# A change to a kernel

A Trainium2 kernel in Tile for eight cores. Each change is traced through the code before it is run; then its result is given, and at the end why.

## The inputs

From the reference program:

~~~python
D_MODEL = 2048
BATCH = 1
SEQ = 128
DEPTH = 1
DEC_BATCH = 1
DEC_SEQ = 512
PAST_LEN = 256
GRID_W = 64
N_HEADS_A = 8
HEAD_K = 128
HEAD_V = 128
WIDTH_A = N_HEADS_A * HEAD_V
N_GROUPS_B = 8
GROUP_C = 128
WIDTH_B = N_GROUPS_B * GROUP_C
MIX_WIDTH = WIDTH_A + WIDTH_B
SGU_CHUNK = 128
DELTA_CHUNK = 64
SHORT_CONV = 5
FFN_CONV = 3
D_FF = 5632
N_MOD = 6
EPS = 1e-6
QK_WIDTH = N_HEADS_A * HEAD_K
QKV_WIDTH = 2 * QK_WIDTH + WIDTH_A
IN_OFFSETS = (QKV_WIDTH, QKV_WIDTH + WIDTH_A, QKV_WIDTH + WIDTH_A + 2 * N_HEADS_A,
              QKV_WIDTH + WIDTH_A + 4 * N_HEADS_A, QKV_WIDTH + WIDTH_A + 4 * N_HEADS_A + WIDTH_B)
P_IN = QKV_WIDTH + WIDTH_A + 4 * N_HEADS_A + 2 * WIDTH_B
kernel_name = "hybrid_gdn_gmlp_flow_step"
_first_inputs = setup_float32
_narrow_inputs = setup_float32
~~~

The reference program's inputs, by name, type and shape, before any split over the cores:

~~~text
x_prompt: bfloat16 [1, 128, 2048]
x_sample: bfloat16 [1, 512, 2048]
state_fwd: bfloat16 [1, 1, 8, 128, 128]
state_bwd: bfloat16 [1, 1, 8, 128, 128]
c: bfloat16 [1, 2048]
c_ctx: bfloat16 [2048]
w_ada: bfloat16 [1, 2048, 12288]
b_ada: bfloat16 [1, 12288]
norm1_w: bfloat16 [1, 2048]
w_in: bfloat16 [1, 2048, 6176]
conv_a_w: bfloat16 [1, 1, 5, 3072]
a_log: bfloat16 [1, 2, 8]
dt_bias: bfloat16 [1, 2, 8]
gdn_norm_w: bfloat16 [1, 128]
sgu_norm_w: bfloat16 [1, 1024]
sgu_w: bfloat16 [1, 8, 128, 128]
sgu_b: bfloat16 [1, 8, 128]
w_out: bfloat16 [1, 2048, 2048]
norm2_w: bfloat16 [1, 2048]
w_up: bfloat16 [1, 2048, 11264]
ffn_conv_w: bfloat16 [1, 3, 3, 11264]
ffn_conv_b: bfloat16 [1, 11264]
w_down: bfloat16 [1, 5632, 2048]
final_norm_w: bfloat16 [2048]
~~~

## The kernel

This version passes the check below. Parts that the changes do not touch are left out, as marked.

~~~python
from collections import deque
import ml_dtypes
import numpy as np
import concourse.bass as bass
from concourse import mybir
F32 = mybir.dt.float32
BF = mybir.dt.bfloat16
A = mybir.AluOpType
AF = mybir.ActivationFunctionType
AX = mybir.AxisListType.X
SP = {mybir.EngineType.SP}
ALLC = ("core_a", "core_b", "hbm")
GROUPS = [list(range(8))]
D = 2048
KT = 16
EPS = 1e-6
FF = 704
LEVELS = (1, 2, 4, 8, 16, 32, 64)
FILL = (3, 3, 4, 4, 4, 4, 4)
def input_shard_spec():
    return {
        "c": (None, ALLC),
        "c_ctx": (ALLC,),
        "w_ada": (None, ALLC, None),
        "state_fwd": (None, None, ALLC, None, None),
        "state_bwd": (None, None, ALLC, None, None),
        "a_log": (None, None, ALLC),
        "dt_bias": (None, None, ALLC),
        "sgu_norm_w": (None, ALLC),
        "sgu_w": (None, ALLC, None, None),
        "sgu_b": (None, ALLC, None),
        "w_down": (None, ALLC, None),
        "norm2_w": (None, ALLC),
        "final_norm_w": (ALLC,),
    }
def _consts():
    n = np.arange(128)
    p, f = n[:, None], n[None, :]
    ident = (p == f).astype(np.float32)
    cum = np.stack([(p <= f), (p >= f)], 1).astype(np.float32)
    big = np.float32(1e30)
# ... lines 42 to 50 left out
    mk = []
    for m in LEVELS:
        full = (p // (2 * m) == f // (2 * m)) & ((p // m) % 2 == 0) & ((f // m) % 2 == 1)
        odd = full.reshape(128, 64 // m, 2, m)[:, :, 1].reshape(128, 64)
# ... lines 55 to 57 left out
    mk = np.stack(mk, 1).astype(np.float32)
    ca = np.concatenate([ident, np.ones((128, 128), np.float32)], 1)
    cb = np.concatenate([cum.reshape(128, -1), neg.reshape(128, -1), mk.reshape(128, -1)], 1)
    return ca.astype(ml_dtypes.bfloat16), cb.astype(ml_dtypes.bfloat16)
def kernel(tc, ins, outs):
    nc = tc.nc
    te, ve, se, po, sy = nc.tensor, nc.vector, nc.scalar, nc.gpsimd, nc.sync
    def exchange(out, src, stream=None, **pat):
        with tc.collective(replica_groups=GROUPS, shared_outs=[out], sems=1, stream=stream) as cc:
            (recv,) = cc.sems
            inc = cc.remote_dma_broadcast_einops(out, src, remote_sem=recv, **pat)
            cc.wait_inc(recv, inc, acquire=[out])
    def gather(out, src, pattern="R p f -> S p R f", stream=None):
        exchange(out, src, stream, repeat=pattern)
    def alltoall(out, src, pattern="R p S f -> S p R f", stream=None):
        exchange(out, src, stream, rearrange=pattern)
    pid = nc.partition_id()
    ca_np, cb_np = _consts()
    ca_d = nc.inline_tensor(ca_np, name="csta")
# ... lines 77 to 83 left out
    def at(kb, shape, dt, name, bufs=1):
        return bg.tile(shape, dt, name=name, offset=int(kb * 1024), bufs=bufs)
    def bank(tag="f", dt=F32):
        return psp.tile([128, 512 if dt == F32 else 1024], dt, name="ps_" + tag, tag=tag)
    ca = per.tile([128, 256], BF, name="ca")
    sy.dma_start(out=ca[:], in_=ca_d[:, :])
    ident, ones = ca[:, 0:128], ca[:, 128:256]
    stA, stB, stC, stD = (per.tile([128, 128], BF, name="st" + n) for n in "ABCD")
    for st_ in (stB, stA, stD, stC):
        ve.memset(st_[:], 0.0)
    def rows(ap):
        return ap.rearrange("(a p) -> a p", p=128)
    se.dma_start(out=stB[0:2, :], in_=rows(ins["c_ctx"][:]))
    se.dma_start(out=stB[2:4, :], in_=rows(ins["c"][0, :]))
    se.dma_start(out=stA[0:96, :], in_=rows(ins["b_ada"][0, :]))
    se.dma_start(out=stA[96:112, :], in_=rows(ins["norm1_w"][0, :]))
    se.dma_start(out=stA[112:114, :], in_=rows(ins["norm2_w"][0, :]))
    se.dma_start(out=stA[114:116, :], in_=rows(ins["final_norm_w"][:]))
# ... lines 102 to 106 left out
    wab = per.tile([128, KT, 32], BF, name="wab")
    NCB = 256 + 512 + 7 * 128
    cb = per.tile([128, NCB], BF, name="cb")
# ... lines 110 to 112 left out
    adb = per.tile([128, 2, 2], BF, name="adb")
# ... lines 114 to 116 left out
    st0 = per.tile([128, 2, 128], BF, name="st0")
    sguw = per.tile([128, 128], BF, name="sguw")
    sgub = per.tile([1, 128], BF, name="sgub")
    snw = per.tile([128, 128], BF, name="snw")
    xo = per.tile([128, 5, 256], BF, name="xo")
    ada2 = [at(56 + 8 * q, [128, 2, 2048], BF, f"ada2_{q}") for q in range(4)]
    wo = at(100, [128, KT, 256], BF, "wo")
    def load_x(i):
        sy.dma_start(out=xt[i][:], in_=ins["x_prompt"][0] if i == 0 else ins["x_sample"][0, (i - 1) * 128 : i * 128, :])
    def load_w(dst, col):
        sy.dma_start(out=dst, in_=w_in[:, :, bass.ds(col + pid * 128, 128)])
    mhalf = per.tile([128, 1], F32, name="mhalf")
    po.memset(mhalf[:], -0.5)
    epst = per.tile([128, 1], F32, name="epst")
    po.memset(epst[:], EPS)
    def rsqrt(out, src):
        return po.tensor_tensor(out, src, mhalf[0 : out.shape[0], :].to_broadcast([out.shape[0], out.shape[-1]]), op=A.pow)
    def rsqrt_act(out, src, scale):
        return se.activation(out, src, AF.Abs_reciprocal_sqrt, scale=scale, bias=epst[0 : out.shape[0], :])
    with tc.manual_schedule(engines=SP):
        for i in range(4):
# ... lines 138 to 141 left out
    pB = bank("f", BF)
    te.transpose(pB[:, 0:128], stB[:], ident)
    csil = per.tile([128, 2, 2], BF, name="csil")
    se.activation(csil[:].rearrange("p k v -> p v k"), pB[:, 0:4].rearrange("p (v k) -> p v k", v=2), AF.Silu)
    pA = bank("f", BF)
    te.transpose(pA[:, 0:128], stA[:], ident)
    colA = per.tile([128, 128], F32, name="colA")
    mods = per.tile([128, 96, 2], F32, name="mods")
    def ada_mm(wtile, lo, n, pm):
        for t in range(n):
            for k in range(2):
                te.matmul(
                    pm[:, (lo + t) * 2 : (lo + t) * 2 + 2],
                    lhsT=wtile[:, k, t * 128 : (t + 1) * 128],
                    rhs=csil[:, k, :],
                    start=k == 0,
                    stop=k == 1,
                )
    def mod_sum(lo, n, rec):
        o = mods[:, lo : lo + n].rearrange("p t v -> p (t v)")
        ve.tensor_reduce(o, rec.rearrange("p r f -> p f r"), axis=AX, op=A.add)
        ve.tensor_tensor(
            mods[:, lo : lo + n],
            mods[:, lo : lo + n],
            colA[:, lo : lo + n].unsqueeze(2).to_broadcast([128, n, 2]),
            op=A.add,
        )
    ssx = per.tile([128, 6], F32, name="ssx")
    rsx = per.tile([128, 6], F32, name="rsx")
    hT = at(0, [128, KT, 640], BF, "hT")
    hflat = hT[:].rearrange("p k t -> p (k t)")
    def ss_act(i, a, b, c):
        se.activation(hflat[:, i * D + a : i * D + b], xt[i][:, a:b], AF.Square, accum_out=ssx[:, c : c + 1])
    def ss_dve(i, a, b, c):
        ve.scalar_tensor_tensor(
            hflat[:, i * D + a : i * D + b], xt[i][:, a:b], 1.0, xt[i][:, a:b], A.mult, A.mult, accum_out=ssx[:, c : c + 1]
        )
    def rstd_x(i):
        ve.tensor_scalar(rsx[:, i : i + 1], ssx[:, i : i + 1], 1.0 / D, EPS, A.mult, A.add)
        rsqrt(rsx[:, i : i + 1], rsx[:, i : i + 1])
    def scale_x(i):
        ve.tensor_scalar(xt[i][:], xt[i][:], rsx[:, i : i + 1], None, A.mult)
    first = per.tile([1, 1], BF, name="first")
    first_f = per.tile([1, 1], F32, name="first_f")
    a1 = per.tile([128, 16, 2], F32, name="a1")
# ... lines 187 to 189 left out
    with tc.manual_schedule(engines={mybir.EngineType.DVE, mybir.EngineType.Activation}):
        ve.tensor_copy(first[:], ca[0:1, bass.ds(pid, 1)])
        ss_act(0, 0, D, 0)
        ss_dve(1, 0, D, 1)
# ... lines 194 to 273 left out
    CH = (1, 4, 2, 3, 0)
    GR = ((0, 2), (2, 4), (4, 5))
# ... lines 276 to 279 left out
    ZT = []
# ... lines 281 to 291 left out
    XX = at(47.5, [128, 5, 2, 256], BF, "XX")
# ... lines 293 to 295 left out
    def small(name, dt=F32, shape=(128, 5, 2)):
        return per.tile(list(shape), dt, name=name)
    zm = per.tile([128, 7, 2, 128], BF, name="zm")
    wabs = per.tile([128, KT, 4], BF, name="wabs")
    abt = per.tile([128, 5, 4], F32, name="abt")
# ... lines 301 to 306 left out
    E = per.tile([128, 5, 4, 128], BF, name="E")
    colB = per.tile([128, 16], F32, name="colB")
    gnw = per.tile([128, 1], F32, name="gnw")
# ... lines 310 to 318 left out
    ja = per.tile([128, 128], BF, name="ja")
    jk = per.tile([128, 128], BF, name="jk")
    colC = per.tile([128, 110], F32, name="colC")
    i32 = per.tile([128, 32], BF, name="i32")
    m2 = per.tile([128, 128], F32, name="m2")
    mo = per.tile([128, 4, 2, 2], F32, name="mo")
    a2 = per.tile([128, 2, 2], F32, name="a2")
    sg = per.tile([128, 5, 128], BF, name="sg")
    gsv = at(149, [128, 5, 128], BF, "gsv")
    uT = at(150.25, [128, 640], BF, "uT")
    sst = per.tile([128, 5], F32, name="sst")
    rsv = per.tile([128, 5], F32, name="rsv")
    ssr = per.tile([128, 8, 5], F32, name="ssr")
    swT = per.tile([128, 128], BF, name="swT")
    obT = per.tile([128, 640], BF, name="obT")
    svn = at(152.75, [128, 5, 128], BF, "svn")
    idf = per.tile([128, 128], F32, name="idf")
    sso = per.tile([128, 5], F32, name="sso")
    rso = per.tile([128, 5], F32, name="rso")
    oaS = [per.tile([128, n], BF, name=f"oaS{n}") for n in (384, 256)]
    og = per.tile([128, 5, 128], BF, name="og")
    Sb = per.tile([128, 2, 4, 128], BF, name="Sb")
    sto = per.tile([128, 2, 128], BF, name="sto")
    xoT = at(42.25, [128, 2, 640], BF, "xoT")
    nth = [0]
    def scratch():
        nth[0] += 1
        return at(44 + nth[0] % 3, [128, 256], F32, f"th{nth[0]}")
    def silu2(dst, src, n):
        for a in range(0, n, 256):
            b = min(n, a + 256)
            th = scratch()
            se.activation(th[:, 0 : b - a], src[:, a:b], AF.Tanh, scale=0.5)
            ve.scalar_tensor_tensor(dst[:, a:b], th[:, 0 : b - a], 1.0, src[:, a:b], A.add, A.mult)
    fills = deque()
    def fill(n):
        while n > 0 and fills:
            fills.popleft()()
            n -= 1
    def fill_project(w, evac_s, evac_p):
        box = {}
        def sample(k):
            if k == 0:
                box["s"] = bank("f")
            for kk in (k, k + 1):
                te.matmul(
                    box["s"][:], lhsT=w[:, kk, :], rhs=hT[:, kk, 128:640], start=kk == 0, stop=kk == KT - 1
                )
            if k == KT - 2:
                evac_s(box["s"][:])
        def prompt(k):
            if k == 0:
                box["p"] = bank("f")
            for kk in range(k, k + 8):
                te.matmul(
                    box["p"][:, 0:128], lhsT=w[:, kk, :], rhs=hT[:, kk, 0:128], start=kk == 0, stop=kk == KT - 1
                )
            if k == KT - 8:
                evac_p(box["p"][:, 0:128])
        fills.extend([lambda k=k: sample(k) for k in range(0, KT, 2)])
        fills.extend([lambda k=k: prompt(k) for k in range(0, KT, 8)])
    def fill_tokmajor(w, evac):
        box = {}
        def piece(i, k):
# ... lines 383 to 392 left out
            if k == 8 and i == 0:
                evac(slice(0, 1), p[:, 0:128])
        fills.extend([lambda i=i, k=k: piece(i, k) for i in (1, 2, 3, 4, 0) for k in (0, 8)])
    def conv_in(j):
        fill_project(
            wq[:, j],
            lambda p: se.copy(xpad[:, j, 134:646], p),
            lambda p: ve.tensor_copy(xpad[:, j, 2:130], p),
        )
    def conv5(dst, i, j):
        off = 0 if i == 0 else 132 + (i - 1) * 128
        for s in range(5):
            te.matmul(
                dst, lhsT=xpad[:, j, off + s : off + s + 128], rhs=dconv[:, j * 5 + s, :], start=s == 0, stop=s == 4
            )
    def cols(ap, m, par):
        return ap.rearrange("p (b t m) -> p b t m", t=2, m=m)[:, :, par, :]
    def cols2(ap, m, par):
        return ap.rearrange("p d (b t m) -> p d b t m", t=2, m=m)[:, :, :, par, :]
    def compact(ap, m):
        return ap.rearrange("p d (b m) -> p d b m", m=m)
    def ATt(i, d):
        return E[:, i, 2 * d, :]
    def XT(i, d):
        return XX[:, CH.index(i), d, (1 - d) * 128 : (1 - d) * 128 + 128]
    ET = mybir.EngineType
    ordered = tc.manual_schedule(engines={ET.PE, ET.DVE, ET.Activation})
    ordered.__enter__()
    ve.tensor_copy(
        wabs[:], wab[:].rearrange("p k (q h) -> p k q h", h=8)[:, :, :, bass.ds(pid, 1)].rearrange("p k q h -> p k (q h)")
    )
    ve.tensor_copy(zm[:], zmask.unsqueeze(2).to_broadcast([128, 7, 2, 128]))
    conv_in(1)
    fill(99)
    pab = bank("g")
    for i in range(5):
# ... lines 429 to 436 left out
    pB2 = bank("g", BF)
    te.transpose(pB2[:, 0:128], stD[:], ident)
    ve.tensor_copy(abt[:].rearrange("p c q -> p (c q)"), pab[:, 0:20])
    ve.tensor_tensor(spt[:], abt[:, :, 0:2], adb[:, 1, :].unsqueeze(1).to_broadcast([128, 5, 2]), op=A.add)
    ve.tensor_scalar(srel[:], spt[:], 0.0, None, A.max)
    ve.scalar_tensor_tensor(sneg[:], srel[:], -2.0, spt[:], A.mult, A.add)
    se.activation(ealog[:], adb[:, 0, :], AF.Exp)
    se.activation(ebe[:], abt[:, :, 2:4], AF.Exp, scale=-1.0)
    se.activation(sneg[:], sneg[:], AF.Exp)
    ve.tensor_scalar(ebe[:], ebe[:], 1.0, None, A.add)
    ve.reciprocal(beta[:], ebe[:])
    se.activation(sneg[:], sneg[:], AF.Ln, bias=1.0)
    se.activation(lnb[:], ebe[:], AF.Ln)
    ve.tensor_copy(colB[:], pB2[:, 0:16])
    ve.tensor_tensor(spt[:], srel[:], sneg[:], op=A.add)
    ve.scalar_tensor_tensor(glog[:], spt[:], -1.0, ealog[:].unsqueeze(1).to_broadcast([128, 5, 2]), A.mult, A.mult)
    ve.tensor_copy(ghl[:, 0], glog[:])
    ve.tensor_tensor(ghl[:, 1], glog[:], ghl[:, 0], op=A.subtract)
    ve.tensor_tensor(
        dconv[:],
        ident.unsqueeze(1).to_broadcast([128, 15, 128]),
        colB[:, 0:15].unsqueeze(2).to_broadcast([128, 15, 128]),
        op=A.mult,
    )
    ve.tensor_scalar(gnw[:], colB[:, 15:16], 0.5, None, A.mult)
    conv_in(0)
    fill(99)
    pg = bank("g")
    for d in range(2):
        for h in range(2):
            te.matmul(pg[:, d * 5 : d * 5 + 5], lhsT=cum[:, d, :], rhs=ghl[:, h, :, d], start=h == 0, stop=h == 1)
    for h in range(2):
        te.matmul(pg[:, 10:20], lhsT=ones, rhs=ghl[:, h].rearrange("p c d -> p (c d)"), start=h == 0, stop=h == 1)
    ve.tensor_copy(gc[:].rearrange("p c d -> p d c"), pg[:, 0:10].rearrange("p (d c) -> p d c", d=2))
    ve.tensor_scalar(ngc[:], gc[:], -1.0, None, A.mult)
# ... lines 472 to 480 left out
    def conv_kq(c):
        i = CH[c]
        pc = bank("g")
        conv5(pc[:, 0:128], i, 0)
        conv5(pc[:, 128:256], i, 1)
        silu2(kq[:, i, :], pc, 256)
    def decays(c):
        i = CH[c]
        pE = bank("f")
        te.matmul(pE[:], lhsT=ident, rhs=negm, start=True, stop=False)
        for d in range(2):
            for h in range(2):
                te.matmul(
                    pE[:, d * 256 : d * 256 + 256],
                    lhsT=ghl[:, h, i, d : d + 1].to_broadcast([128, 128]),
                    rhs=cum[:, d, :].unsqueeze(1).to_broadcast([128, 2, 128]),
                    start=False,
                    stop=h == 1 and d == 1,
                )
        for d in range(2):
            se.activation(E[:, i, 2 * d, :], pE[:, d * 256 : d * 256 + 128], AF.Exp, bias=ngc[:, i, d : d + 1])
            se.activation(
                E[:, i, 2 * d + 1, :],
                pE[:, d * 256 + 128 : d * 256 + 256],
                AF.Exp,
                bias=lnb[:, i, d : d + 1],
                scale=-1.0,
            )
    def norm_a(g):
        lo, hi = GR[g]
        for c in range(lo, hi):
            i = CH[c]
            se.activation(ja[:], kq[:, i, 0:128], AF.Square, accum_out=ssq[:, c, 0:1])
            ve.scalar_tensor_tensor(
                jk[:], kq[:, i, 128:256], 1.0, kq[:, i, 128:256], A.mult, A.mult, accum_out=ssq[:, c, 1:2]
            )
        rg = rqk[:, lo:hi].rearrange("p c a -> p (c a)")
        ve.tensor_scalar(rg, ssq[:, lo:hi].rearrange("p c a -> p (c a)"), 4.0 * EPS, None, A.add)
        return rsqrt(rg, rg)
    def norm_b(g):
        for c in range(*GR[g]):
            i = CH[c]
            ve.tensor_scalar(kn[:, i, :], kq[:, i, 128:256], rqk[:, c, 1:2], None, A.mult)
            ve.tensor_scalar(qn[:, i, :], kq[:, i, 0:128], rqk[:, c, 0:1], 128.0**-0.5, A.mult, A.mult)
            pT = bank("g", BF)
            te.transpose(pT[:, 0:128], qn[:, i, :], ident)
            te.transpose(pT[:, 128:256], kn[:, i, :], ident)
            se.copy(kqT[:, i, :], pT[:, 0:256])
    def norm_c(g):
        for c in range(*GR[g]):
            i = CH[c]
            pG = bank("g")
            te.matmul(pG[:, 0:256], lhsT=kqT[:, i, 128:256], rhs=kqT[:, i, :], start=True, stop=True)
            Ei = E[:, i].rearrange("p (d f) t -> p d (f t)", f=2)
            ve.tensor_tensor(Ei, pG[:, 0:256].unsqueeze(1).to_broadcast([128, 2, 256]), Ei, op=A.mult)
    conv_in(2)
    def conv_v(cs):
        p = bank("f")
        for n, i in enumerate(cs):
            conv5(p[:, n * 128 : (n + 1) * 128], i, 2)
        silu2(vv[:, cs[0] : cs[-1] + 1].rearrange("p c e -> p (c e)"), p, 128 * len(cs))
    fills.extend([lambda: conv_v((1, 2)), lambda: conv_v((3, 4)), lambda: conv_v((0,))])
    box2 = {}
    def ada_piece(q, h):
        if q == 0 and h == 0:
            box2["pm"] = bank("f")
        for t in range(8 * h, 8 * h + 8):
            for k in range(2):
                o = (q * 16 + t) * 2
                te.matmul(
                    box2["pm"][:, o : o + 2],
                    lhsT=ada2[q][:, k, t * 128 : (t + 1) * 128],
                    rhs=csil[:, k, :],
                    start=k == 0,
                    stop=k == 1,
                )
        if q == 3 and h == 1:
            ve.tensor_copy(m2[:], box2["pm"][:, 0:128])
    fills.extend([lambda q=q, h=h: ada_piece(q, h) for q in range(4) for h in range(2)])
    conv_kq(0)
    conv_kq(1)
    norm_a(0)
    conv_kq(2)
    conv_kq(3)
    decays(0)
    norm_a(1)
    conv_kq(4)
    decays(1)
    norm_b(0)
    last_rqk = norm_a(2)
    fill(1)
    decays(2)
    norm_c(0)
    norm_b(1)
    fill(1)
    decays(3)
    norm_c(1)
    norm_b(2)
    fill(1)
    decays(4)
    fill(1)
    norm_c(2)
    kdec = at(136, [128, 5, 2, 128], BF, "kdec")
    qdec = at(138.5, [128, 5, 2, 128], BF, "qdec")
    qdT = at(141, [128, 5, 2, 128], BF, "qdT")
    nwT = at(143.5, [128, 5, 2, 128], BF, "nwT")
    with tc.issue_after(last_rqk.ins):
        for i in CH[:4]:
            for d in range(2):
                po.tensor_scalar(kbg[:, i, d, :], kn[:, i, :], beg[:, i, d : d + 1], 0.0, A.mult, A.add)
    def operands():
        for i in CH:
            for d in range(2):
                po.tensor_scalar(vb[:, i, d, :], vv[:, i, :], beta[:, i, d : d + 1], 0.0, A.mult, A.add)
                po.tensor_scalar(kdec[:, i, d, :], kn[:, i, :], kdx[:, i, d : d + 1], 0.0, A.mult, A.add)
        for i in CH[:4]:
            for d in range(2):
                po.tensor_scalar(qdec[:, i, d, :], qn[:, i, :], egc[:, i, d : d + 1], 0.0, A.mult, A.add)
    def modulation():
        box2["mr2"] = at(26, [128, 8, 128], F32, "mr2")
        gather(box2["mr2"][:], m2[:])
        wup = box2["wup"] = at(56, [128, KT, 1408], BF, "wup")
        wup_src = ins["w_up"][0].rearrange("(t p) n -> p t n", p=128)
        for h in range(2):
            base = h * 5632
            sy.dma_start(out=wup[:, :, h * 640 : h * 640 + 640], in_=wup_src[:, :, bass.ds(base + pid * FF, 640)])
            sy.dma_start(
                out=wup[:, :, 1280 + h * 64 : 1344 + h * 64], in_=wup_src[:, :, bass.ds(base + 640 + pid * FF, 64)]
            )
    def ffn_conv_cols():
        pC_ = bank("g", BF)
        te.transpose(pC_[:, 0:128], stC[:], ident)
        ve.tensor_copy(colC[:], pC_[:, 0:110])
        for q in range(4):
            ve.tensor_copy(i32[32 * q : 32 * q + 32, :], ident[32 * q : 32 * q + 32, 32 * q : 32 * q + 32])
    fills.append(modulation)
    fills.append(operands)
    fills.append(ffn_conv_cols)
    def evac_g(sl, p):
        n = (sl.stop - sl.start) * 128
        silu2(sg[:, sl].rearrange("p c e -> p (c e)"), p, n)
    def evac_sv(sl, p):
        se.activation(gsv[:, sl].rearrange("p c e -> p (c e)"), p, AF.Gelu_apprx_tanh)
        for i in range(sl.start, sl.stop):
            se.activation(ja[:], gsv[:, i, :], AF.Square, accum_out=sst[:, i : i + 1])
    fill_tokmajor(wt[:, 1], evac_g)
    fill_tokmajor(wt[:, 0], evac_sv)
    def after_sv():
        gather(ssr[:], sst[:], stream="s")
    fills.append(after_sv)
    fill_project(
        wu,
        lambda p: se.activation(uT[:, 128:640], p, AF.Gelu_apprx_tanh),
        lambda p: se.activation(uT[:, 0:128], p, AF.Gelu_apprx_tanh),
    )
    def merge_a(li, m, g):
        lo, hi = GR[g]
        nq = 2 * (hi - lo)
        z = ZT[g][li]
        p1 = bank("g")
        for c in range(lo, hi):
            for d in range(2):
                par = 1 - d
                q = 2 * (c - lo) + d
                te.matmul(
                    p1[:, q * 64 : q * 64 + 64],
                    lhsT=E[:, CH[c], 2 * d + 1, :],
                    rhs=cols(XX[:, c, d, par * 128 : par * 128 + 128], m, par),
                    start=True,
                    stop=True,
                )
        ve.tensor_tensor(
            cols2(z[:, :, m : m + 128], m, 0),
            compact(p1[:, 0 : nq * 64].rearrange("p (q t) -> p q t", t=64), m),
            compact(zm[:, li].rearrange("p c (d t) -> p (c d) t", d=2)[:, 0:nq], m),
            op=A.mult,
        )
        return p1
    def merge_b(li, m, g, p1):
        lo, hi = GR[g]
        nq = 2 * (hi - lo)
        z = ZT[g][li]
        last = m == 64
        for c in range(lo, hi):
            q = 2 * (c - lo)
            zf, zb = z[:, q, 0:128], z[:, q + 1, m : m + 128]
            Xf, Xb = XX[:, c, 0, 0:128], XX[:, c, 1, 128:256]
            o = q * 64
            te.matmul(p1[:, 256 + o : 320 + o], lhsT=Xf, rhs=cols(zf, m, 1), start=True, stop=True)
            te.matmul(p1[:, o + 64 : o + 128], lhsT=Xb, rhs=cols(zb, m, 0), start=True, stop=True)
            if not last:
                te.matmul(p1[:, 320 + o : 384 + o], lhsT=zb, rhs=cols(Xb, m, 1), start=True, stop=True)
                te.matmul(p1[:, o : o + 64], lhsT=zf, rhs=cols(Xf, m, 0), start=True, stop=True)
        pv_ = p1[:].rearrange("p (s c d t) -> p s c d t", s=2, d=2, t=64)
        if last:
            for s, d in ((1, 0), (0, 1)):
                xv = XX[:, lo:hi, d, s * 192 : s * 192 + 64]
                ve.tensor_tensor(xv, xv, pv_[:, s, 0 : hi - lo, d, :], op=A.add)
            return
        XS = XX[:, lo:hi].rearrange("p c d (s f) -> p (c d) s f", s=2)
        for s in range(2):
            xv = cols2(XS[:, :, s, :], m, s)
            ve.tensor_tensor(
                xv,
                xv,
                compact(p1[:, s * 256 : s * 256 + nq * 64].rearrange("p (q t) -> p q t", t=64), m),
                op=A.add,
            )
    for li, m in enumerate(LEVELS):
        p1s = [merge_a(li, m, g) for g in range(3)]
        fill(2)
        for g in range(3):
            merge_b(li, m, g, p1s[g])
        fill(FILL[li])
        if li == 4:
            for i in CH[:4]:
                pQ = bank("g", BF)
                for d in range(2):
                    te.transpose(pQ[:, d * 128 : d * 128 + 128], qdec[:, i, d, :], ident)
                se.copy(qdT[:, i].rearrange("p d t -> p (d t)"), pQ[:, 0:256])
    for i in CH[:4]:
        pw = bank("g")
        for d in range(2):
            te.matmul(pw[:, d * 128 : d * 128 + 128], lhsT=kbg[:, i, d, :], rhs=XT(i, d), start=True, stop=True)
        se.mul(nwT[:, i].rearrange("p d t -> p (d t)"), pw[:, 0:256], -1.0)
    vn = at(52.5, [128, 5, 2, 128], BF, "vn")
    Sf = at(55, [128, 2, 128], F32, "Sf")
    fill(1)
    for s in range(4):
        pvs = []
        for d in range(2):
            i = 1 + s if d == 0 else 4 - s
            sb = st0[:, d, :] if s == 0 else Sb[:, d, s, :]
            pv = bank("g")
            pvs.append(pv)
            te.matmul(pv[:, 0:128], lhsT=XT(i, d), rhs=vb[:, i, d, :], start=True, stop=False)
            te.matmul(pv[:, 0:128], lhsT=nwT[:, i, d, :], rhs=sb, start=False, stop=True)
            if d == 0:
                ve.tensor_copy(vn[:, i, d, :], pv[:, 0:128])
            else:
                se.copy(vn[:, i, d, :], pv[:, 0:128])
        fill(1)
        if s < 3:
            for d in range(2):
                i = 1 + s if d == 0 else 4 - s
                te.matmul(pvs[d][:, 128:256], lhsT=kdec[:, i, d, :], rhs=vn[:, i, d, :], start=True, stop=True)
            for f32 in range(2):
                for d in range(2):
                    i = 1 + s if d == 0 else 4 - s
                    sf = st0[:, d, :] if s == 0 else Sf[:, d, :]
                    o = Sf[:, d, :] if f32 else Sb[:, d, s + 1, :]
                    ve.scalar_tensor_tensor(o, sf, egl[:, i, d : d + 1], pvs[d][:, 128:256], A.mult, A.add)
            fill(1)
        else:
            pvs = []
            for d in range(2):
                pv = bank("g")
                pvs.append(pv)
                te.matmul(pv[:, 0:128], lhsT=XT(0, d), rhs=vb[:, 0, d, :], start=True, stop=True)
                ve.tensor_copy(vn[:, 0, d, :], pv[:, 0:128])
    oaG = [at(10, [128, 8, 384], BF, "oaG0"), at(16, [128, 8, 256], BF, "oaG1")]
    def out_a(chunks, lo):
        po_ = bank("g")
        hi = lo + len(chunks)
        for c, i in enumerate(chunks):
            o = po_[:, c * 128 : (c + 1) * 128]
            n = 0
            for d in range(2):
                s = i - 1 if d == 0 else 4 - i
                if i > 0:
                    sb = st0[:, d, :] if s == 0 else Sb[:, d, s, :]
                    te.matmul(o, lhsT=qdT[:, i, d, :], rhs=sb, start=n == 0, stop=False)
                    n += 1
                te.matmul(o, lhsT=ATt(i, d), rhs=vn[:, i, d, :], start=n == 0, stop=d == 1)
                n += 1
            se.activation(ja[:], o, AF.Square, accum_out=sso[:, lo + c : lo + c + 1])
        rsqrt_act(rso[:, lo:hi], sso[:, lo:hi], 1.0 / 128)
        for c, i in enumerate(chunks):
            ve.scalar_tensor_tensor(
                og[:, lo + c, :], po_[:, c * 128 : (c + 1) * 128], rso[:, lo + c : lo + c + 1], sg[:, i, :], A.mult, A.mult
            )
    def out_b(chunks, lo, dst):
        pto = bank("g", BF)
        for c, i in enumerate(chunks):
            te.transpose(pto[:, c * 128 : (c + 1) * 128], og[:, lo + c, :], ident)
        ve.tensor_scalar(dst, pto[:, 0 : len(chunks) * 128], gnw[:], None, A.mult)
    def sgu_a():
        ve.tensor_reduce(rsv[:], ssr[:].rearrange("p r f -> p f r"), axis=AX, op=A.add)
        ve.tensor_scalar(rsv[:], rsv[:], 1.0 / 1024, EPS, A.mult, A.add)
        rsqrt(rsv[:], rsv[:])
        pw_ = bank("f", BF)
        te.transpose(pw_[:, 0:128], sguw[:], ident)
        ve.tensor_copy(swT[:], pw_[:, 0:128])
    def sgu_b():
        pmx, pmp = bank("f"), bank("f")
        for i in range(5):
            ve.scalar_tensor_tensor(svn[:, i, :], gsv[:, i, :], rsv[:, i : i + 1], snw[:], A.mult, A.mult)
            o = pmp[:, 0:128] if i == 0 else pmx[:, (i - 1) * 128 : i * 128]
            te.matmul(o, lhsT=svn[:, i, :], rhs=swT[:], start=True, stop=False)
            te.matmul(o, lhsT=ones[0:1, :], rhs=sgub[:], start=False, stop=True)
        ve.tensor_tensor(obT[:, 128:640], pmx[:], uT[:, 128:640], op=A.mult)
        ve.tensor_tensor(obT[:, 0:128], pmp[:, 0:128], uT[:, 0:128], op=A.mult)
    fill(99)
    rsqrt_act(first_f[:], epst[0:1, :], 1.0)
    sgu_a()
    out_a((0, 1, 2), 0)
    sgu_b()
    obg = at(0, [128, 8, 640], BF, "obg")
    gather(obg[:], obT[:])
    out_b((0, 1, 2), 0, oaS[0][:])
    gather(oaG[0][:], oaS[0][:], stream="a")
    out_a((3, 4), 3)
    for t in range(2):
        px = bank("f", BF)
        for i in range(5):
            te.transpose(px[:, i * 128 : (i + 1) * 128], xo[:, i, t * 128 : (t + 1) * 128], ident)
        ve.tensor_copy(xoT[:, t, :], px[:, 0:640])
    out_b((3, 4), 3, oaS[1][:])
    gather(oaG[1][:], oaS[1][:], stream="b")
    pvs = []
    for d in range(2):
        pv = bank("g")
        te.matmul(pv[:, 128:256], lhsT=kdec[:, 0, d, :], rhs=vn[:, 0, d, :], start=True, stop=True)
        se.copy(sto[:, d, :], pv[:, 128:256])
    ve.tensor_copy(idf[:], ident)
    mod_sum(32, 64, box2["mr2"][:])
    wup = box2["wup"]
    ve.tensor_copy(mo[:], mods[:, 32:96].rearrange("p (m t) v -> p m t v", m=4)[:, :, bass.ds(pid * 2, 2), :])
    ve.scalar_tensor_tensor(
        a2[:], mo[:, 2], 1.0, colA[:, 112:114].unsqueeze(2).to_broadcast([128, 2, 2]), A.add, A.mult
    )
    xres = at(32, [128, 2, 640], F32, "xres")
    x1 = at(37, [128, 2, 640], F32, "x1")
    SETS = (
        (384, ((0, 128, 0, 0), (128, 256, 128, 1))),
        (256, ((384, 256, 0, 1),)),
    )
    xm = [per.tile([128, 2, 386], BF, name="xmA"), per.tile([128, 2, 256], BF, name="xmB")]
    ve.tensor_copy(xm[0][:, :, 384:386], mo[:, 1])
    h2 = [at(108, [128, 8, 2, 386], BF, "h2A"), at(120.5, [128, 8, 2, 256], BF, "h2B")]
    rsB = [at(52.5, [128, 384], F32, "rsA"), at(54, [128, 256], F32, "rsBB")]
    sqs = [at(146.5, [128, 2, 384], BF, "sq0"), at(148, [128, 2, 256], BF, "sq1")]
    def wout(si, half, t, src):
        N, segs = SETS[si]
        pb = bank("f")
        for r in range(8):
            te.matmul(
                pb[:, 0:N], lhsT=wo[:, 8 * half + r, t * 128 : (t + 1) * 128], rhs=src(r), start=r == 0, stop=r == 7
            )
        for c0, n, o, v in segs:
            ve.scalar_tensor_tensor(
                (x1 if half == 0 else xres)[:, t, c0 : c0 + n],
                pb[:, o : o + n],
                mo[:, 0, t, v : v + 1],
                (xres if half == 0 else xoT)[:, t, c0 : c0 + n],
                A.mult,
                A.add,
            )
    def ob_part(si):
        c0, c1 = (0, 384) if si == 0 else (384, 640)
        for t in range(2):
            wout(si, 1, t, lambda r: obg[:, r, c0:c1])
    def oa_part(si):
        N, segs = SETS[si]
        for t in range(2):
            wout(si, 0, t, lambda r: oaG[si][:, r, :])
            for c0, n, o, v in segs:
                ve.tensor_scalar(xm[si][:, t, o : o + n], x1[:, t, c0 : c0 + n], a2[:, t, v : v + 1], None, A.mult)
                se.activation(sqs[si][:, t, o : o + n], x1[:, t, c0 : c0 + n], AF.Square)
        gather(h2[si][:].rearrange("p r t f -> p r (t f)"), xm[si][:].rearrange("p t f -> p (t f)"), stream=("a", "b")[si])
    def rstd_gather(si):
        nt = SETS[si][0] // 128
        pss = bank("g")
        for c in range(nt):
            for t in range(2):
                te.matmul(
                    pss[:, c : c + 1],
                    lhsT=sqs[si][:, t, c * 128 : (c + 1) * 128],
                    rhs=ones[:, 0:1],
                    start=t == 0,
                    stop=t == 1,
                )
        ssl = per.tile([128, nt], F32, name=f"ssl{si}")
        se.copy(ssl[:], pss[:, 0:nt])
        ssg = per.tile([128, 8, nt], F32, name=f"ssg{si}")
        gather(ssg[:], ssl[:], stream=("s", None)[si])
        return ssg
    def rstd_bcast(si, ssg):
        nt = SETS[si][0] // 128
        rsl = per.tile([128, nt], F32, name=f"rsl{si}")
        ve.tensor_reduce(rsl[:], ssg[:].rearrange("p r f -> p f r"), axis=AX, op=A.add)
        rsqrt_act(rsl[:], rsl[:], 1.0 / D)
        pbc = bank("g")
        for c in range(nt):
            te.matmul(
                pbc[:, c * 128 : (c + 1) * 128],
                lhsT=rsl[:, c : c + 1].to_broadcast([128, 128]),
                rhs=idf[:],
                start=True,
                stop=True,
            )
        ve.tensor_copy(rsB[si][:], pbc[:, 0 : nt * 128])
    ob_part(0)
    oa_part(0)
    ssgs = [rstd_gather(0)]
    ob_part(1)
    oa_part(1)
    ssgs.append(rstd_gather(1))
    ordered.__exit__(None, None, None)
    dgp = at(24, [128, 11, 9, 32], BF, "dgp")
    for ct in range(11):
        if ct < 10:
            w_ = colC[:, 0:90].rearrange("p (h t c) -> p h t c", h=2, c=5)[:, ct // 5, :, ct % 5]
        else:
            w_ = colC[:, 90:99]
        po.tensor_tensor(
            dgp[:, ct],
            i32[:].unsqueeze(1).to_broadcast([128, 9, 32]),
            w_.unsqueeze(2).to_broadcast([128, 9, 32]),
            op=A.mult,
        )
    def bcol(blocks, name):
        b = per.tile([128, 4], F32, name=name)
        for i in range(4):
            for cg, ct in blocks[i]:
                po.tensor_copy(
                    b[32 * cg : 32 * cg + 32, i : i + 1], colC[32 * i : 32 * i + 32, 99 + ct : 100 + ct]
                )
        return b
    TAIL = (
# ... lines 911 to 915 left out
    GATE = tuple(tuple((j, j) for j in range(4)) for _ in range(4))
    VAL = tuple(tuple((j, 5 + j) for j in range(4)) for _ in range(4))
# ... lines 918 to 924 left out
    for i in range(4):
        for j in range(4):
            sy.dma_start(
                out=wdn[32 * j : 32 * j + 32, i, :], in_=wd[128 * j + 32 * i : 128 * j + 32 * i + 32, :]
            )
    for n, b in enumerate((0, 1, 2, 4)):
        sy.dma_start(out=wdn[32 * n : 32 * n + 32, 4, :], in_=wd[512 + 32 * b : 544 + 32 * b, :])
    for n, b in enumerate((3, 5)):
        sy.dma_start(out=wdn[32 * n : 32 * n + 32, 5, :], in_=wd[512 + 32 * b : 544 + 32 * b, :])
    PADW = 660 + 130
# ... lines 935 to 939 left out
    biasC = per.tile([128, 11, 2], F32, name="biasC")
    def pgrid(ct):
        return pads[:, ct, 0:660].rearrange("p (r f) -> p r f", r=10)
    ORDER = (4, 9, 10, 0, 1, 2, 3, 5, 6, 7, 8)
    def up(si, ct):
        N = SETS[si][0]
        M = 386 if si == 0 else 256
        ps_ = bank("f" if ct % 2 else "g")
        for k in range(KT):
            te.matmul(
# ... lines 950 to 969 left out
    def bg_ts(si):
        cnt[0] += 1
        return at(100 + 1.5 * (cnt[0] % 4), [128, 384], F32, f"ts{cnt[0]}")
    actT = at(45, [128, 6, 640], BF, "actT")
    def conv(blocks, si):
# ... lines 975 to 977 left out
        for tap in range(9):
            dy, dx = tap // 3, tap % 3
            for i, cg, ct in order:
                r = slice(32 * i, 32 * i + 32)
                te.matmul(
# ... lines 983 to 987 left out
                    tile_position=(32 * i, 32 * cg),
                    skip_group_check=True,
                )
        if si == 0:
            for tap in range(3):
                for i, cg, ct in order:
                    r = slice(32 * i, 32 * i + 32)
                    te.matmul(
# ... lines 996 to 1000 left out
                        tile_position=(32 * i, 32 * cg),
                        skip_group_check=True,
                    )
        return pcs
    NA = 320
    def conv_tail(si):
# ... lines 1007 to 1010 left out
        for i in range(4):
            src = pcs[i][:, 0:NA]
            if i < 2:
                se.activation(gtl[64:96, i, :], src[0:32], AF.Silu, bias=bT[0:32, i : i + 1])
                se.activation(gt5[i][96:128, :], src[32:64], AF.Silu, bias=bT[32:64, i : i + 1])
            else:
                se.activation(gt5[i - 2][64:96, :], src[0:32], AF.Silu, bias=bT[0:32, i : i + 1])
        for i in range(4):
            src = pcs[i][:, 0:NA]
            if i < 2:
                ve.scalar_tensor_tensor(
                    actT[32 * i : 32 * i + 32, 4, c], src[64:96], bT[64:96, i : i + 1], gtl[64:96, i, :], A.add, A.mult
                )
            else:
                o = actT[64:128, 4, c] if i == 2 else actT[0:64, 5, c]
                ve.scalar_tensor_tensor(
                    o, src[64:128], bT[64:128, i : i + 1], gt5[i - 2][64:128, :], A.add, A.mult
                )
    gts = [at(108 + 2.5 * si, [128, 4, NA], BF, f"gts{si}") for si in range(2)]
    def conv_gate(si):
        pcs = conv(GATE, si)
        for i in range(4):
            se.activation(gts[si][:, i, :], pcs[i][:, 0:NA], AF.Silu, bias=bG[:, i : i + 1])
    def conv_val(si):
        pcs = conv(VAL, si)
        for i in range(4):
            ve.scalar_tensor_tensor(
                actT[:, i, si * NA : si * NA + NA], pcs[i][:, 0:NA], bV[:, i : i + 1], gts[si][:, i, :], A.add, A.mult
            )
    KORD = (4, 5, 0, 1, 2, 3)
    DOWN = (
# ... lines 1042 to 1045 left out
    def down(g, tags="fg"):
        c0, N, _ = DOWN[g]
        part = at((56, 66, 72)[g], [128, 16, N], BF, f"part{g}")
        for t in range(16):
            ps_ = bank(tags[t % 2])
            for n, k in enumerate(KORD):
                kk = 64 if k == 5 else 128
                te.matmul(
                    ps_[:, 0:N],
                    lhsT=wdn[0:kk, k, t * 128 : (t + 1) * 128],
                    rhs=actT[0:kk, k, c0 : c0 + N],
                    start=n == 0,
                    stop=n == 5,
                )
            if t % 2:
                se.copy(part[:, t, :], ps_[:, 0:N])
            else:
                ve.tensor_copy(part[:, t, :], ps_[:, 0:N])
        rec = at((76, 86, 92)[g], [128, 8, 2 * N], BF, f"rec{g}")
        alltoall(rec[:], part[:].rearrange("p (s t) f -> p s (t f)", s=8))
        return rec
    def finish_tokens(g, rec):
        c0, N, tiles = DOWN[g]
# ... lines 1069 to 1103 left out
        rsy = per.tile([128, nt], F32, name=f"rsy{g}")
# ... lines 1105 to 1139 left out
~~~

## The check

Each version is built for the chip and then run in the instruction-level simulator with its race detector on. The run must end, and the outputs must be finite and agree with the reference within bounds. A version can fail by a data race, a semaphore race, a deadlock, NaN or inf, wrong values, a read of memory that it has not written, or a refusal by the build. The simulator fills memory that was never written with NaN and refuses most reads of bytes that still belong to an earlier tile. Tile gives a tile its slot at its first write; tiles of one tag take their slots in the order in which the code first writes them, while other ready work may be reordered; a deadlock over slots is found when the kernel is built.

## Change 1, to the kernel above

~~~diff
--- before.py
+++ after.py
@@ -16,7 +16,6 @@
 EPS = 1e-6
 FF = 704
 LEVELS = (1, 2, 4, 8, 16, 32, 64)
-FILL = (3, 3, 4, 4, 4, 4, 4)
 def input_shard_spec():
     return {
         "c": (None, ALLC),
@@ -560,25 +559,26 @@
     conv_kq(0)
     conv_kq(1)
     norm_a(0)
+    decays(0)
+    fill(2)
     conv_kq(2)
     conv_kq(3)
-    decays(0)
     norm_a(1)
+    decays(1)
+    fill(2)
     conv_kq(4)
-    decays(1)
+    decays(2)
     norm_b(0)
     last_rqk = norm_a(2)
-    fill(1)
-    decays(2)
+    fill(4)
+    decays(3)
     norm_c(0)
     norm_b(1)
-    fill(1)
-    decays(3)
+    fill(4)
+    decays(4)
     norm_c(1)
     norm_b(2)
-    fill(1)
-    decays(4)
-    fill(1)
+    fill(4)
     norm_c(2)
     kdec = at(136, [128, 5, 2, 128], BF, "kdec")
     qdec = at(138.5, [128, 5, 2, 128], BF, "qdec")
@@ -686,18 +686,43 @@
                 compact(p1[:, s * 256 : s * 256 + nq * 64].rearrange("p (q t) -> p q t", t=64), m),
                 op=A.add,
             )
-    for li, m in enumerate(LEVELS):
-        p1s = [merge_a(li, m, g) for g in range(3)]
-        fill(2)
-        for g in range(3):
-            merge_b(li, m, g, p1s[g])
-        fill(FILL[li])
-        if li == 4:
+    slots = [(li, m, g) for li, m in enumerate(LEVELS) for g in range(3)]
+    prev = None
+    for n, slot in enumerate(slots):
+        p1 = merge_a(*slot)
+        if prev:
+            merge_b(*prev)
+        prev = (*slot, p1)
+        fill(1 + n % 2)
+        if n == 13:
             for i in CH[:4]:
                 pQ = bank("g", BF)
                 for d in range(2):
                     te.transpose(pQ[:, d * 128 : d * 128 + 128], qdec[:, i, d, :], ident)
                 se.copy(qdT[:, i].rearrange("p d t -> p (d t)"), pQ[:, 0:256])
+        if n == 17:
+            mod_sum(32, 64, box2["mr2"][:])
+            ve.tensor_copy(mo[:], mods[:, 32:96].rearrange("p (m t) v -> p m t v", m=4)[:, :, bass.ds(pid * 2, 2), :])
+            ve.scalar_tensor_tensor(
+                a2[:], mo[:, 2], 1.0, colA[:, 112:114].unsqueeze(2).to_broadcast([128, 2, 2]), A.add, A.mult
+            )
+    merge_b(*prev)
+    def sgu_a():
+        ve.tensor_reduce(rsv[:], ssr[:].rearrange("p r f -> p f r"), axis=AX, op=A.add)
+        ve.tensor_scalar(rsv[:], rsv[:], 1.0 / 1024, EPS, A.mult, A.add)
+        rsqrt(rsv[:], rsv[:])
+        pw_ = bank("f", BF)
+        te.transpose(pw_[:, 0:128], sguw[:], ident)
+        ve.tensor_copy(swT[:], pw_[:, 0:128])
+    def sgu_b():
+        pmx, pmp = bank("f"), bank("f")
+        for i in range(5):
+            ve.scalar_tensor_tensor(svn[:, i, :], gsv[:, i, :], rsv[:, i : i + 1], snw[:], A.mult, A.mult)
+            o = pmp[:, 0:128] if i == 0 else pmx[:, (i - 1) * 128 : i * 128]
+            te.matmul(o, lhsT=svn[:, i, :], rhs=swT[:], start=True, stop=False)
+            te.matmul(o, lhsT=ones[0:1, :], rhs=sgub[:], start=False, stop=True)
+        ve.tensor_tensor(obT[:, 128:640], pmx[:], uT[:, 128:640], op=A.mult)
+        ve.tensor_tensor(obT[:, 0:128], pmp[:, 0:128], uT[:, 0:128], op=A.mult)
     for i in CH[:4]:
         pw = bank("g")
         for d in range(2):
@@ -731,6 +756,8 @@
                     o = Sf[:, d, :] if f32 else Sb[:, d, s + 1, :]
                     ve.scalar_tensor_tensor(o, sf, egl[:, i, d : d + 1], pvs[d][:, 128:256], A.mult, A.add)
             fill(1)
+            if s == 1:
+                sgu_a()
         else:
             pvs = []
             for d in range(2):
@@ -764,25 +791,8 @@
         for c, i in enumerate(chunks):
             te.transpose(pto[:, c * 128 : (c + 1) * 128], og[:, lo + c, :], ident)
         ve.tensor_scalar(dst, pto[:, 0 : len(chunks) * 128], gnw[:], None, A.mult)
-    def sgu_a():
-        ve.tensor_reduce(rsv[:], ssr[:].rearrange("p r f -> p f r"), axis=AX, op=A.add)
-        ve.tensor_scalar(rsv[:], rsv[:], 1.0 / 1024, EPS, A.mult, A.add)
-        rsqrt(rsv[:], rsv[:])
-        pw_ = bank("f", BF)
-        te.transpose(pw_[:, 0:128], sguw[:], ident)
-        ve.tensor_copy(swT[:], pw_[:, 0:128])
-    def sgu_b():
-        pmx, pmp = bank("f"), bank("f")
-        for i in range(5):
-            ve.scalar_tensor_tensor(svn[:, i, :], gsv[:, i, :], rsv[:, i : i + 1], snw[:], A.mult, A.mult)
-            o = pmp[:, 0:128] if i == 0 else pmx[:, (i - 1) * 128 : i * 128]
-            te.matmul(o, lhsT=svn[:, i, :], rhs=swT[:], start=True, stop=False)
-            te.matmul(o, lhsT=ones[0:1, :], rhs=sgub[:], start=False, stop=True)
-        ve.tensor_tensor(obT[:, 128:640], pmx[:], uT[:, 128:640], op=A.mult)
-        ve.tensor_tensor(obT[:, 0:128], pmp[:, 0:128], uT[:, 0:128], op=A.mult)
     fill(99)
     rsqrt_act(first_f[:], epst[0:1, :], 1.0)
-    sgu_a()
     out_a((0, 1, 2), 0)
     sgu_b()
     obg = at(0, [128, 8, 640], BF, "obg")
@@ -803,13 +813,7 @@
         te.matmul(pv[:, 128:256], lhsT=kdec[:, 0, d, :], rhs=vn[:, 0, d, :], start=True, stop=True)
         se.copy(sto[:, d, :], pv[:, 128:256])
     ve.tensor_copy(idf[:], ident)
-    mod_sum(32, 64, box2["mr2"][:])
     wup = box2["wup"]
-    ve.tensor_copy(mo[:], mods[:, 32:96].rearrange("p (m t) v -> p m t v", m=4)[:, :, bass.ds(pid * 2, 2), :])
-    ve.scalar_tensor_tensor(
-        a2[:], mo[:, 2], 1.0, colA[:, 112:114].unsqueeze(2).to_broadcast([128, 2, 2]), A.add, A.mult
-    )
-    xres = at(32, [128, 2, 640], F32, "xres")
     x1 = at(37, [128, 2, 640], F32, "x1")
     SETS = (
         (384, ((0, 128, 0, 0), (128, 256, 128, 1))),
@@ -820,34 +824,47 @@
     h2 = [at(108, [128, 8, 2, 386], BF, "h2A"), at(120.5, [128, 8, 2, 256], BF, "h2B")]
     rsB = [at(52.5, [128, 384], F32, "rsA"), at(54, [128, 256], F32, "rsBB")]
     sqs = [at(146.5, [128, 2, 384], BF, "sq0"), at(148, [128, 2, 256], BF, "sq1")]
-    def wout(si, half, t, src):
-        N, segs = SETS[si]
-        pb = bank("f")
-        for r in range(8):
-            te.matmul(
-                pb[:, 0:N], lhsT=wo[:, 8 * half + r, t * 128 : (t + 1) * 128], rhs=src(r), start=r == 0, stop=r == 7
-            )
-        for c0, n, o, v in segs:
-            ve.scalar_tensor_tensor(
-                (x1 if half == 0 else xres)[:, t, c0 : c0 + n],
-                pb[:, o : o + n],
-                mo[:, 0, t, v : v + 1],
-                (xres if half == 0 else xoT)[:, t, c0 : c0 + n],
-                A.mult,
-                A.add,
-            )
+    wbanks = {}
     def ob_part(si):
         c0, c1 = (0, 384) if si == 0 else (384, 640)
         for t in range(2):
-            wout(si, 1, t, lambda r: obg[:, r, c0:c1])
+            pb = wbanks[si, t] = bank("f")
+            for r in range(8):
+                te.matmul(
+                    pb[:, 0 : c1 - c0],
+                    lhsT=wo[:, 8 + r, t * 128 : (t + 1) * 128],
+                    rhs=obg[:, r, c0:c1],
+                    start=r == 0,
+                    stop=False,
+                )
     def oa_part(si):
         N, segs = SETS[si]
         for t in range(2):
-            wout(si, 0, t, lambda r: oaG[si][:, r, :])
+            pb = wbanks[si, t]
+            for r in range(8):
+                te.matmul(
+                    pb[:, 0:N],
+                    lhsT=wo[:, r, t * 128 : (t + 1) * 128],
+                    rhs=oaG[si][:, r, :],
+                    start=False,
+                    stop=r == 7,
+                )
             for c0, n, o, v in segs:
-                ve.tensor_scalar(xm[si][:, t, o : o + n], x1[:, t, c0 : c0 + n], a2[:, t, v : v + 1], None, A.mult)
-                se.activation(sqs[si][:, t, o : o + n], x1[:, t, c0 : c0 + n], AF.Square)
+                ve.scalar_tensor_tensor(
+                    x1[:, t, c0 : c0 + n],
+                    pb[:, o : o + n],
+                    mo[:, 0, t, v : v + 1],
+                    xoT[:, t, c0 : c0 + n],
+                    A.mult,
+                    A.add,
+                )
+                if t == 0:
+                    se.mul(xm[si][:, t, o : o + n], x1[:, t, c0 : c0 + n], a2[:, t, v : v + 1])
+                else:
+                    ve.tensor_scalar(xm[si][:, t, o : o + n], x1[:, t, c0 : c0 + n], a2[:, t, v : v + 1], None, A.mult)
         gather(h2[si][:].rearrange("p r t f -> p r (t f)"), xm[si][:].rearrange("p t f -> p (t f)"), stream=("a", "b")[si])
+        c0, c1 = (0, 384) if si == 0 else (384, 640)
+        se.activation(sqs[si][:], x1[:, :, c0:c1], AF.Square)
     def rstd_gather(si):
         nt = SETS[si][0] // 128
         pss = bank("g")
@@ -881,9 +898,9 @@
             )
         ve.tensor_copy(rsB[si][:], pbc[:, 0 : nt * 128])
     ob_part(0)
+    ob_part(1)
     oa_part(0)
     ssgs = [rstd_gather(0)]
-    ob_part(1)
     oa_part(1)
     ssgs.append(rstd_gather(1))
     ordered.__exit__(None, None, None)
~~~

### Trace

1. Hunks in diff order:
 - `FILL` is deleted.
 - Front section: `decays(c)` moves earlier, and the `fill` counts become 2, 2, 4, 4, 4. Touches tags "f" and "g", and `E`.
 - Merge loop: 21 slots with a one-slot skew between `merge_a` and `merge_b`, `fill(1 + n % 2)`, the `qdT` transposes at n = 13, and `mod_sum`, `mo`, `a2` at n = 17.
 - `sgu_a` and `sgu_b` are defined earlier; `sgu_a()` is called in the scan at s = 1.
 - `xres` and `wout` go. `ob_part` leaves four "f" banks open in `wbanks`, and `oa_part` continues them.
 - `xm` for t = 0 moves to `se.mul`; the square becomes one activation after the gather.
 - `ob_part(1)` precedes `oa_part(0)`.

2. `FILL`: its only printed use, `fill(FILL[li])`, is removed in the same diff. Left-out lines are not judged.

3. Order of the decays. `decays(c)` reads `ghl`, `negm`, `cum`, `ngc` and `lnb`. `lnb` is written by `se.activation(lnb[:], ebe[:], AF.Ln)` and `ngc` by `ve.tensor_scalar(ngc[:], gc[:], -1.0, None, A.mult)`, both before `conv_kq(0)`. `norm_c(g)` multiplies into `E[:, i]`, so `decays` must come first. `norm_c(0)` needs c = 0, 1 and follows `decays(3)`. `norm_c(1)` needs c = 2, 3 and follows `decays(4)`. `norm_c(2)` needs c = 4, also done. `norm_a(2)` still feeds `last_rqk`. No missing producer.

4. The fill queue, numbered from 1. `conv_in(2)` gives 1–10 and `conv_v` 11–13. `ada_piece` is 14–21, `modulation` 22, `operands` 23, `ffn_conv_cols` 24. `fill_tokmajor` twice gives 25–44, `after_sv` is 45, and the `wu` projection 46–55. Front pops are 2 + 2 + 4 + 4 + 4 = 16, so they reach `ada_piece` number 3 and no closure that needs `kdec` or `mr2`. Order inside the queue is kept, so `conv_v` still follows the `xpad[:, 2]` copies.
 In the slots, n = 0 reaches 17, n = 1 reaches 19, n = 3 reaches 22, n = 5 reaches 25, n = 13 reaches 37, n = 17 reaches 43, n = 19 reaches 46 and n = 20 reaches 47.

5. Does n = 13 read `qdec` before it is written? `operands` is number 23, popped at n = 4 (cumulative 23). The transposes come after 37 pops, and `qdec` for `CH[:4]` is written by Pool from `qn` and `egc`. Written first. The first later use of `qdT` is in `out_a`.

6. Does n = 17 read `mr2` too early? `box2["mr2"]` is set by `modulation` at n = 3; its source `m2` is copied by piece number 21, also at n = 3. The DVE wait at n = 17 is on a transfer whose source is already written by earlier DVE work on every core, so no circle forms. `mo` and `a2` keep later readers: `xm[0][:, :, 384:386]` and `oa_part` both follow.

7. Skewed merges. Slot n runs `merge_a(n)`, then `merge_b(n-1)`. First trips: a(0,g0); a(0,g1), b(0,g0); a(0,g2), b(0,g1); a(1,g0), b(0,g2). a(1,g0) needs the XX update of b(0,g0), which was two slots earlier. b(0,g2) writes `XX[:, 4:5]`, disjoint from `XX[:, 0:2]`. At n = 13, a(4,g1) follows b(3,g1) at n = 11. Last: n = 20 does a(6,g2), b(6,g1), and `merge_b(*prev)` finishes g2. `prev` is `(li, m, g, p1)`, which matches the signature. XX is complete before the `nwT` matmuls.
 `ZT[g][li]` is indexed by both. Its allocation is left out; the old loop already held three groups of a level together, while the new overlap of (li, g2) with (li+1, g0) rests on left-out placement.

8. "g" banks. The old loop held three `p1s` at once, so "g" has at least three slots. The new loop holds the current and the previous `p1`. `ffn_conv_cols` (number 24, n = 5) adds one after `merge_b(4)` is issued, so two are unfinished in program order. The `pQ` tiles at n = 13 are drained by `se.copy` one after another. No slot waits on a later instruction.

9. "f" banks in front. `box["s"]` of `conv_in(2)` opens in the first `fill(2)` and closes at pop 8. In that span `decays(1)` and `decays(2)` each take a `pE`, so two are live. `box2["pm"]` opens at pop 14 and closes at 21, with no `decays` in between, as `decays(4)` precedes that fill. Two are known to exist from `pmx, pmp`.

10. `sgu_a` at s = 1. Pops before it: 47 + 1 + 2 + 2 = 52. `after_sv` (45) was issued at n = 19, and pieces up to 44 wrote all of `sst`. `ssr` therefore has its gather before the DVE reduce. `box["s"]` of the `wu` projection is open (46–53), and `pw_` is a second "f" bank, drained by the following copy. Pops 53–55 come at s = 2 and s = 3, so `uT` is complete before `sgu_b`. `rsv` passes through Pool, and `sgu_b` reads it later. No loop of waits.

11. Open accumulation in `wbanks`. `ob_part(0)` and `ob_part(1)` take four "f" tiles, none released until `oa_part` reads it. The fourth tile's first matmul precedes `oa_part(0)` on the ordered PE. Is there a fourth "f" slot? With three, PE would wait on a release that stands behind itself: a deadlock at build. The pool's `bufs` is left out. What is printed: `bank` draws both tags from one pool `psp` with no `bufs` of its own, each tile is 2 KiB, "g" has at least three slots, and the Trainium skill's PSUM page gives eight banks per partition. With two tags, four each fills PSUM exactly, and `conv_gate` reads four `pcs` at once. Four is the likely value, not a proven one.
 Between `ob_part` and the last `oa_part` only `pss` is taken, from "g".

12. Is the accumulation right? The first matmul has `start=r == 0`, and the continuation has `start=False`. The PSUM page says a first-flag clears bits in its own 2 KiB bank only. The four groups and `pss` are in separate banks, so no group's bits are cleared. Old value: mo·pa + (mo·pb + xoT). New: mo·(pa + pb) + xoT, equal apart from rounding. Widths agree: 384 for `oaG[0]`, 256 for `oaG[1]`, and `SETS` segments start at offsets 0 and 128, or 0.

13. `se.mul(xm..., x1..., a2[:, t, v : v + 1])` uses a per-partition fp32 [128, 1] operand. The ScalarE page allows a [128, 1] pointer scale for an ACTIVATE; whether the `mul` wrapper takes it is not printed, so a small doubt stays. In `oa_part`, `xm` has two writers on disjoint t, both before the gather. The square now reads `x1[:, :, c0:c1]`, shape [128, 2, 384] or [128, 2, 256], equal to `sqs[si]`, after both t are written; `rstd_gather` reads `sqs` afterwards.

14. `xres` removal: its printed users were only in `wout`. `finish_tokens` is left out in part, and the old `xres` held only a partial sum. `box2["wup"]` keeps its line. `x1` remains at 37.

15. Weighing: no printed line reads before its writer or forms a cycle. The riskiest new access is the fourth "f" bank in `ob_part(1)`. It closes through `bank` drawing "f" and "g" alike from `psp`, if that pool has four slots a tag. Second are the `ZT` placement and the `se.mul` operand. The forecast is that the version passes, with a slot deadlock as the main alternative.

Verdict before the run: it passes the check (chance of passing: 77 in 100).

### Result

The version passed the check.

## Why change 1 passed

A near version read memory that it had not written, or went out of bounds:

~~~text
concourse.bass_interp.WorkerFailure: Worker process crashed during simulation: 1 (exit code 1), 2 (exit code 1), 3 (exit code 1), 4 (exit code 1), 5 (exit code 1), 6 (exit code 1), 7 (exit code 1), 8 (exit code 1)
Worker 1 raised RuntimeError: Attempt to read data for sbuf tensor ssr_515 (id: 94) accessed memory that's uninitialized
(The other workers' errors are in this exception's `raised`, and on stderr.)
~~~

From that version to this one:

~~~diff
--- before.py
+++ after.py
@@ -561,21 +561,23 @@
     norm_a(0)
     decays(0)
+    fill(2)
     conv_kq(2)
     conv_kq(3)
     norm_a(1)
     decays(1)
+    fill(2)
     conv_kq(4)
     decays(2)
     norm_b(0)
     last_rqk = norm_a(2)
-    fill(2)
+    fill(4)
     decays(3)
     norm_c(0)
     norm_b(1)
-    fill(2)
+    fill(4)
     decays(4)
     norm_c(1)
     norm_b(2)
-    fill(2)
+    fill(4)
     norm_c(2)
     kdec = at(136, [128, 5, 2, 128], BF, "kdec")
~~~

The easiest place to break was the early `sgu_a()` in the scan at `s == 1`. Its first instruction, `ve.tensor_reduce(rsv[:], ssr[:]...)`, needs `gather(ssr[:], sst[:], stream="s")`, which is issued only when the closure `after_sv` is popped. Queue order is 10 for `conv_in(2)`, 3 `conv_v`, 8 `ada_piece`, 3 more, and 20 token-major pieces, so `after_sv` is number 45. Before the change, `fill(99)` emptied the queue ahead of `sgu_a()`.

In this version the front pops 2 + 2 + 4 + 4 + 4 = 16, the 21 slots pop 31, and the `fill(1)` ahead of the scan with the four inside it pop 5 before `sgu_a()`: 52 in all. Number 45 goes at n = 19, so the gather is traced first. Its `cc.wait_inc(recv, inc, acquire=[out])` holds no engine by itself; it makes the accesses to `ssr` that come later on the same core wait for the count, and the reduce is one of them.

The near version pops only 2 + 2 + 2 = 6 at the front. The same sum gives 42, three short of 45. The reduce is then traced ahead of the gather that fills `ssr`, and the message names `ssr_515` as uninitialized. The three `fill(4)` and two new `fill(2)` lines prevent that. A read traced ahead of that `wait_inc` is not covered by its `acquire=`, so it waits for nothing and finds bytes that were never written.

The four open `wbanks` also held, so tag "f" evidently offers at least four slots.

The trace in hindsight. The forecast was right. Step 10 decided it, on the closure numbering of step 4: 47 + 1 + 2 + 2 = 52 pops before `sgu_a()`, with `after_sv` at 45. The near run confirms that count from the other side, at 42. Step 15 ranked the fourth "f" bank as the riskiest access, while the near run broke at the `ssr` read that step 10 had closed. Steps 7 and 11 rested on left-out lines, the `ZT` placement and the pool's `bufs`. The pass settles both for this build, along with the `se.mul` operand of step 13. It settles nothing about a chip run, which is not run.

To carry over. When a consumer is moved ahead of a `fill(99)` that used to drain a queue of closures, number the closures and count the pops up to the new place; the producing closure must already be popped.
